# A change to a kernel

A Trainium2 kernel in Tile. Each change is traced through the code before it is run; then its result is given, and at the end why.

## The inputs

From the reference program:

~~~python
D_MODEL = 1024
BATCH = 1
SEQ = 512
DEPTH = 1
GRID_W = 64
CTX_LEN = 256
EPS = 1e-6
SSM_WIDTH = 512
SSM_GROUP = 16
SSM_GROUPS = SSM_WIDTH // SSM_GROUP
SSM_STATE = 64
DT_MIN = 1e-3
DT_MAX = 1e-1
MLA_HEADS = 8
QK_NOPE = 64
QK_ROPE = 32
QK_DIM = QK_NOPE + QK_ROPE
V_DIM = 64
Q_LORA = 384
KV_LORA = 256
ROPE_THETA = 10000.0
Q_BLOCK = 128
IN_SPLITS = (SSM_WIDTH, SSM_WIDTH + Q_LORA, SSM_WIDTH + Q_LORA + KV_LORA, SSM_WIDTH + Q_LORA + KV_LORA + QK_ROPE)
IN_COLS = IN_SPLITS[-1] + 2 * D_MODEL
N_EXPERTS = 16
EXPERT_FF = 2816
CAPACITY_FACTOR = 2
kernel_name = "hybrid_s5_mla_ec_moe_diffusion_block"
~~~

The reference program's inputs, by name, type and shape:

~~~text
x: float32 [1, 512, 1024]
c: float32 [1, 1024]
ctx: float32 [1, 256, 1024]
c_ctx: float32 [1024]
w_ada: float32 [1, 1024, 6144]
b_ada: float32 [1, 6144]
norm1_g: float32 [1, 1024]
norm2_g: float32 [1, 1024]
w_in: float32 [1, 1024, 3232]
q_a_g: float32 [1, 384]
w_qb: float32 [1, 384, 768]
kv_a_g: float32 [1, 256]
w_kvb: float32 [1, 256, 1024]
q_norm_g: float32 [1, 96]
k_norm_g: float32 [1, 96]
w_mla_o: float32 [1, 512, 1024]
ssm_lam_re: float32 [1, 2, 32, 64]
ssm_lam_im: float32 [1, 2, 32, 64]
ssm_log_dt: float32 [1, 2, 32]
ssm_b_re: float32 [1, 2, 32, 64, 16]
ssm_b_im: float32 [1, 2, 32, 64, 16]
ssm_c_re: float32 [1, 2, 32, 16, 64]
ssm_c_im: float32 [1, 2, 32, 16, 64]
ssm_d: float32 [1, 512]
w_glu: float32 [1, 512, 512]
b_glu: float32 [1, 512]
w_ssm_o: float32 [1, 512, 1024]
w_out: float32 [1, 1024, 1024]
w_router: float32 [1, 1024, 16]
w_e_gate: float32 [1, 16, 1024, 2816]
w_e_up: float32 [1, 16, 1024, 2816]
w_e_down: float32 [1, 16, 2816, 1024]
~~~

## The kernel

This version passes the check below. Parts that the changes do not touch are left out, as marked.

~~~python
import math
from contextlib import ExitStack
import concourse.bass as bass
import concourse.tile as tile
from concourse import mybir
from concourse._compat import with_exitstack
F32 = mybir.dt.float32
F32R = mybir.dt.float32r
I32 = mybir.dt.int32
U32 = mybir.dt.uint32
AF = mybir.ActivationFunctionType
ALU = mybir.AluOpType
AX = mybir.AxisListType
PSUM = bass.MemoryType.PSUM
DRAM = bass.MemoryType.DRAM
D = 1024
SEQ = 512
CTX = 256
L = 8
NCX = CTX // L
NXX = SEQ // L
NCH = NCX + NXX
NH = 8
NE = 16
CAP = 64
FF = 2816
EPS = 1e-6
# ... lines 28 to 30 left out
TWO_PI = 2.0 * math.pi
# ... lines 32 to 34 left out
RMAGIC = 12582912.0
GELU_C = math.sqrt(2.0 / math.pi)
PK = {}
# ... lines 38 to 44 left out
NPK = _off
NTRI = 193
NR, NL = 12, 7
RING = "rrrrlll" + "rrl" * 4
MARK = None
@with_exitstack
def hybrid_block(ctx: ExitStack, tc: tile.TileContext, A, out, dbg=None, stop=99):
    nc = tc.nc
    V, S, G, T = nc.vector, nc.scalar, nc.gpsimd, nc.tensor
    dma, dmr = nc.sync.dma_start, G.dma_start
    def pool(name, st=ctx, **kw):
        return st.enter_context(tc.tile_pool(name=name, bufs=kw.pop("bufs", 1), reuse_waits="tile", **kw))
    const = ctx.enter_context(tc.tile_pool(name="const", bufs=1))
    psw = ctx.enter_context(tc.tile_pool(name="psw", bufs=2, space=PSUM))
    psa = ctx.enter_context(tc.tile_pool(name="psa", bufs=2, space=PSUM))
    psg = ctx.enter_context(tc.tile_pool(name="psg", bufs=2, space=PSUM))
    dram = ctx.enter_context(tc.tile_pool(name="dram", bufs=1, space=DRAM))
    cur = {}
    def cst(name, shape, dt=F32, p="const"):
        return (const if p == "const" else cur[p]).tile(shape, dt, name=name, tag=name)
    def tl(p, name, shape, dt=F32):
        return cur[p].tile(shape, dt, name=name, tag=p)
    def sm(name, shape, dt=F32):
        return cur["sml"].tile(shape, dt, name=name, tag="sm")
    def pa(name, shape=(128, 512)):
        return psa.tile(list(shape), F32, name=name, tag="pa")
    def pg(name, shape=(128, 512)):
        return psg.tile(list(shape), F32, name=name, tag="pg")
    def pw(name, shape=(128, 2, 512)):
        return psw.tile(list(shape), F32, name=name, tag="pw")
    def dt_(name, shape, dt=F32):
        return dram.tile(shape, dt, name=name, tag=name)
    def tt(o, a, b, op, e=None):
        (e or V).tensor_tensor(o, a, b, op=op)
    def mul(o, a, b, e=None):
        tt(o, a, b, ALU.mult, e)
    def add(o, a, b, e=None):
        tt(o, a, b, ALU.add, e)
    def sub(o, a, b, e=None):
        tt(o, a, b, ALU.subtract, e)
    def ts(o, a, s1, s2=None, o0=ALU.mult, o1=ALU.add, e=None):
        if s2 is None:
            (e or V).tensor_scalar(o, a, s1, None, op0=o0)
        else:
            (e or V).tensor_scalar(o, a, s1, s2, op0=o0, op1=o1)
    def stt(o, a, s, b, o0, o1, e=None):
        (e or V).scalar_tensor_tensor(o, a, s, b, op0=o0, op1=o1)
    def split(src, hi, lo, scale=1.0, e=None):
        S.activation(hi, src, AF.Copy, scale=scale)
        if scale == 1.0:
            sub(lo, src, hi.bitcast(F32), e)
        else:
            stt(lo, src, scale, hi.bitcast(F32), ALU.mult, ALU.subtract, e)
    def mm3(o, a, b, first, last):
        T.matmul(o, a[0], b[0], start=first, stop=False)
        T.matmul(o, a[0], b[1], start=False, stop=False)
        T.matmul(o, a[1], b[0], start=False, stop=last)
    def rsqrt_g(o, v, shape):
        h = sm("rs_h", shape, I32)
        V.tensor_scalar(h, v.bitcast(I32), 1, None, op0=ALU.logical_shift_right)
        yield
        y = sm("rs_y", shape, I32)
        ts(y, h, -1.0, 1597463007.0)
        y = y.bitcast(F32)
        yield
        t = sm("rs_t", shape)
        for i in range(3):
            mul(t, y, y)
            yield
            stt(t, t, -0.5, v, ALU.mult, ALU.mult)
            yield
            stt(o if i == 2 else y, t, 1.5, y, ALU.add, ALU.mult)
            yield
    def rsqrt(o, v, shape):
        for _ in rsqrt_g(o, v, shape):
            pass
    MARK and MARK("const")
    pk = cst("pk", [128, NPK])
    dma(pk, A["pk"])
    def P(n):
        o, w = PK[n]
        return pk[:, o:o + w]
    ident = P("ident")
    ones = cst("ones", [128, 1])
    V.memset(ones, 1.0)
    acol = cst("acol", [128, 3, 4, 4, 2])
    msum = cst("msum", [128, 16])
    krt = cst("krt", [128, 6, 32])
    cur["sml"] = pool("sml", bufs=18)
    us = dt_("us", [4, 128, 8, 128])
    gs = dt_("gs", [16, 128, 512])
    kd = dt_("kd", [4, 128, 240])
    ys = dt_("ys", [128, 4, 512])
    kvd = dt_("kvd", [2, 128, 2, 768])
    qad = dt_("qad", [2, 128, 3, 512])
    win = A["w_in"].rearrange("(k p) n -> p k n", p=128)
    wada = A["w_ada"].rearrange("(k p) n -> p k n", p=128)
    sc2v = cst("sc2v", [128, 2, 8])
    scv = cst("scv", [128, 8, 2, 16])
    rows = {}
    ph1 = ctx.enter_context(ExitStack())
    ph1s = ctx.enter_context(ExitStack())
    for n, k in (("dt", 5), ("bt", 1), ("qq", 1), ("zz", 1), ("early", 1), ("ptmp", 2), ("bd", 1), ("kc", 1),
                 ("rt", 1), ("rr", 2), ("xc", 1), ("pt", 2), ("m4", 2), ("uu", 1), ("yb", 1)):
        cur[n] = pool(n, ph1s, bufs=k, side="right")
    cur["hxp"] = pool("hxp", ph1, bufs=5)
    def ada_part(p, k, w):
        for q in range(4):
            T.matmul(p[32 * q:32 * q + 32, :], scv[:, k].rearrange("p s n -> p (s n)"), w[q], start=(k == 0), stop=(k == 7))
    def ada_end(t, p, r):
        S.copy(r, p)
        pc = pg(f"adac{t}", (128, 4, 8))
        for b in range(4):
            T.matmul(pc[:, b, :], r[:, 128 * b:128 * b + 128], ident[:, 0:128:16], start=True, stop=True)
        bc = P("bada")[:, 16 * t:16 * t + 16].rearrange("p (q b) -> p q b", q=4)
        add(acol[:, t], pc.rearrange("p b (q s) -> p q b s", s=2), bc[:, :, :, None].to_broadcast([128, 4, 4, 2]))
        rows[t] = r
    def wada_src(t, kn, kh, q):
        return wada[:, kn * kh:kn * kh + kn, (4 * t + q) * 512:(4 * t + q + 1) * 512]
    MARK and MARK("prologue")
    pha = ph1.enter_context(ExitStack())
    for n, k in (("xx", 4), ("jk", 1)):
        cur[n] = pool(n, pha, bufs=k)
    man = ph1.enter_context(ExitStack())
    man.enter_context(tc.manual_schedule())
    xv = A["x"].rearrange("(c l) d -> c l d", l=L)
    cv = A["ctx"].rearrange("(c l) d -> c l d", l=L)
    X = []
    for j in range(4):
        t = tl("xx", f"X{j}", [NCH, 2, D])
        dma(t[0:NCX], cv[:, 2 * j:2 * j + 2, :])
        dma(t[NCX:NCH], xv[:, 2 * j:2 * j + 2, :])
        X.append(t)
    craw = cst("craw", [128, 2, 32, 16], p="early")
    dma(craw, A["ssm_c"])
    braw = tl("qq", "braw", [128, 2, 32, 16])
    dma(braw, A["ssm_b"])
    hc = tl("hxp", "hc", [128, 8, 256])
    wt = {}
    def wada_load(kh, tags):
        q = 0
        while q < 4:
            n, big = tags.pop(0)
            t = tl(n, f"wada{kh}{q}", [128, 2, 2, 512] if big else [128, 1, 2, 512])
            for i in range(1 + big):
                wt[kh, q] = t[:, i]
                dma(t[:, i], wada_src(0, 2, kh, q))
                q += 1
    wada_load(0, [("hxp", 1), ("hxp", 1)])
    wada_load(1, [("hxp", 1), ("hxp", 1)])
    wada_load(2, [("m4", 0), ("m4", 0), ("rr", 0), ("rr", 0)])
    S.activation(sc2v[:, 0], P("c"), AF.Silu)
    S.activation(sc2v[:, 1], P("cc"), AF.Silu)
    for s in range(2):
        V.tensor_copy(scv[:, :, s, :], sc2v[:, s, :, None].to_broadcast([128, 8, 16]))
    lre, lim = P("lre"), P("lim")
    W32 = [128, 32]
    def rr(*gs):
        gs = list(gs)
        while gs:
            for g in list(gs):
                if next(g, rr) is rr:
                    gs.remove(g)
    def late_by(n, g):
        for _ in range(n):
            yield
        yield from g
    def c32(name):
        return cst(name, W32, p="early")
    def expm1_parts(a, ex, em1):
        k = sm("ek", W32)
        ts(k, a, LOG2E, RMAGIC)
        yield
        ts(k, k, RMAGIC, -127.0, ALU.subtract, ALU.max)
        yield
        ts(k, k, 127.0, None, ALU.min)
        yield
        f = sm("ef", W32)
        stt(f, k, -LN2_HI, a, ALU.mult, ALU.add)
        yield
        stt(f, k, -LN2_LO, f, ALU.mult, ALU.add)
        yield
        t = sm("et", W32)
        ts(t, f, 1.0 / math.factorial(9))
        ki = sm("eki", W32, I32)
        ts(ki, k, 127.0, None, ALU.add)
        yield
        ks = sm("eks", W32, I32)
        V.tensor_scalar(ks, ki, 23, None, op0=ALU.logical_shift_left)
        s = ks.bitcast(F32)
        for n in range(8, 0, -1):
            stt(t, t, 1.0 / math.factorial(n), f, ALU.add, ALU.mult)
            yield
        mul(t, t, s)
        yield
        add(ex, t, s)
        if em1 is not None:
            stt(em1, s, -1.0, t, ALU.add, ALU.add)
        yield
    MARK and MARK("s5par")
    ssx = cst("ssx", [NCH, L])
    rstd = cst("rstd1", [NCH, L])
    for l in range(L):
        jk = tl("jk", "sqj", [NCH, D])
        S.activation(jk, X[l // 2][:, l % 2, :], AF.Square, accum_out=ssx[:, l:l + 1])
    dtv, za, zb = c32("dtv"), c32("za"), c32("zb")
    ex, em1 = c32("ex"), c32("em1")
    sh, ch, br, ab = c32("sh"), c32("ch"), c32("br"), c32("ab")
    sb, cb = c32("sb"), c32("cb")
    nre, nim = c32("nre"), c32("nim")
    def trig():
        mul(zb, lim, dtv)
        yield
        kk_ = sm("kk", W32)
        ts(kk_, zb, 1.0 / TWO_PI, RMAGIC)
        yield
        ts(kk_, kk_, RMAGIC, None, ALU.subtract)
        yield
        for cst_, src in ((P2_A, zb), (P2_B, br), (P2_C, br)):
            stt(br, kk_, -cst_, src, ALU.mult, ALU.add)
            yield
        ts(br, br, 0.5, math.pi / 2, ALU.mult, ALU.min)
        yield
        ts(br, br, -math.pi / 2, None, ALU.max)
        yield
        ts(ab, br, -1.0, None)
        yield
        tt(ab, ab, br, ALU.max)
        yield
        ts(ab, ab, -1.0, math.pi / 2, ALU.mult, ALU.add)
        yield
        ts(ab, ab, 0.0, None, ALU.max)
        yield
    def xnorm(hf):
        l0 = 4 * hf
        vx = sm("vx", [NCH, 4])
        ts(vx, ssx[:, l0:l0 + 4], 1.0 / D, EPS)
        yield
        yield from rsqrt_g(rstd[:, l0:l0 + 4], vx, [NCH, 4])
        for l in range(l0, l0 + 4):
            ts(X[l // 2][:, l % 2, :], X[l // 2][:, l % 2, :], rstd[:, l:l + 1])
            yield
    xt = []
    def xt_half(hf):
        if not hf:
            xt.extend([tl("pt", "xTa", [128, 4, 512]), tl("bt", "xTb", [128, 4, 512])])
        for kp in range(4):
            p = pw("xT")
            pv = p[:, :, 0:4 * NCH].rearrange("p k (l c) -> p k l c", l=4)
            k = 2 * kp
            for kk in range(2):
                for l in range(4):
                    lx = 4 * hf + l
                    T.transpose(pv[:, kk, l, :], X[lx // 2][:, lx % 2, 128 * (k + kk):128 * (k + kk) + 128],
                                ident[0:NCH, 0:NCH])
            S.copy(xt[k // 4][:, k % 4:k % 4 + 2, 256 * hf:256 * hf + 256].rearrange("p k (l c) -> p k l c", l=4),
                   pv[:, :, :, NCX:])
            V.tensor_copy(hc[:, k:k + 2, 128 * hf:128 * hf + 128].rearrange("p k (l c) -> p k l c", l=4),
                          pv[:, :, :, :NCX])
            for _ in range(4):
                yield
    def cmul(o, a, b, shape, mk=None, e=None):
        mk = mk or sm
        u, w = mk("cm_u", shape), mk("cm_w", shape)
        sh2 = [shape[0], 2] + shape[2:]
        mul(u, a, b[:, 0:1].to_broadcast(sh2), e)
        mul(w, a[:, ::-1], b[:, 1:2].to_broadcast(sh2), e)
        sub(o[:, 0], u[:, 0], w[:, 0], e)
        add(o[:, 1], u[:, 1], w[:, 1], e)
    def dtl(name, shape):
        return tl("dt", name, shape)
    def bcm(x, n):
        return x.to_broadcast([128, 2, n, 32])
# ... lines 318 to 340 left out
        yield
        for o, m0, rev in ((lt_, 0, 1), (lq, 1, 0)):
            for dr in range(2):
                src = lp[:, :, m0:m0 + 8].rearrange("p r m (g d q) -> p g d r q m", d=2, q=4)[:, :, dr]
                dst = o.rearrange("p r (g d q) m -> p g d r q m", d=2, q=4)[:, :, dr]
                for g in range(4):
                    V.tensor_copy(dst[:, g], src[:, g, :, :, ::-1] if dr == rev else src[:, g])
                    yield
            if o is lt_:
                ts(lt_[:, 1], lt_[:, 1], -1.0)
    def powers2():
        stt(sb, sh, 2.0, ch, ALU.mult, ALU.mult)
        yield
        mul(nim, ex, sb)
        yield
        V.tensor_copy(lp[:, 1, 1], nim)
        V.memset(lp[:, 0, 0], 1.0)
        V.memset(lp[:, 1, 0], 0.0)
        yield
        mul(r8, ex, ex)
        yield
        mul(r8, r8, r8)
        yield
        mul(r8, r8, r8)
        yield
    def rot():
        u, w = sm("nu", W32), sm("nw", W32)
        mul(u, cb, cb)
        mul(w, sb, sb)
        yield
        add(u, u, w)
        yield
        ts(u, u, -0.5, 1.5)
        yield
        mul(e8[:, 0, 0], cb, u)
        mul(e8[:, 0, 1], sb, u)
        yield
        for j in range(9):
            i, o = max(0, j - 3), max(0, j - 2)
            u, w = sm("nu", W32), sm("nw", W32)
            mul(u, e8[:, i, 1], e8[:, i, 1])
            mul(w, e8[:, i, 0], e8[:, i, 1])
            yield
            mul(e8[:, o, 0], e8[:, i, 0], e8[:, i, 0])
            yield
            sub(e8[:, o, 0], e8[:, o, 0], u)
            ts(e8[:, o, 1], w, 2.0, None)
            yield
    def bbar_g():
        inv, t1, t2 = sm("inv", W32), sm("t1", W32), sm("t2", W32)
        mul(t1, lre, lre)
        mul(t2, lim, lim)
        yield
        add(t1, t1, t2)
        yield
        V.reciprocal(inv, t1)
        yield
        mul(t1, nre, lre)
        mul(t2, nim, lim)
        yield
        add(t1, t1, t2)
        yield
        mul(qri[:, 0], t1, inv)
        yield
        mul(t1, nim, lre)
        mul(t2, nre, lim)
        yield
        sub(t1, t1, t2)
        yield
        mul(qri[:, 1], t1, inv)
        yield
        for h in range(2):
            hs_ = slice(16 * h, 16 * h + 16)
            cmul(bbar[:, :, hs_], braw[:, :, hs_], qri[:, :, hs_, None].to_broadcast([128, 2, 16, 16]), [128, 2, 16, 16], dtl)
            yield
    rr(expm1_parts(P("ldt"), dtv, None))
    mul(za, lre, dtv)
    rr(expm1_parts(za, ex, em1), trig(), late_by(5, xnorm(0)))
    S.activation(sh, br, AF.Sin)
    S.activation(ch, ab, AF.Sin)
    rr(xnorm(1), late_by(2, powers2()), late_by(2, powers()), late_by(8, xt_half(0)))
    wada_load(3, [("zz", 0), ("xc", 0), ("xx", 1)])
    pada = pg("ada0")
    for k in range(2):
        ada_part(pada, k, [wt[0, q][:, k] for q in range(4)])
    rr(xt_half(1), rot(), late_by(8, bbar_g()))
    for k in range(2, 8):
        ada_part(pada, k, [wt[k // 2, q][:, k % 2] for q in range(4)])
    PTs, RTs, MTs, BTs, Qs = {}, {}, {}, {}, {}
    SH = [128, 8, 8, 16]
    def lpb(t, ri, gb):
        return t[:, ri, 8 * gb:8 * gb + 8, :, None].to_broadcast(SH)
    def hb(z, ri, gb):
        return z[:, ri, 8 * gb:8 * gb + 8, None, :].to_broadcast(SH)
    def half(z, d):
        return z[:, 4 * d:4 * d + 4]
    def s5_P(gb):
        PT = tl("pt", "PT", [128, 2, 8, 8, 16])
        mul(PT[:, 0], hb(craw, 0, gb), lpb(lt_, 0, gb), G)
        for d in range(2):
            u = tl("ptmp", "pu", [128, 4, 8, 16])
            mul(u, half(hb(craw, 1, gb), d), half(lpb(lt_, 1, gb), d), G)
            add(half(PT[:, 0], d), half(PT[:, 0], d), u, G)
        mul(PT[:, 1], hb(craw, 0, gb), lpb(lt_, 1, gb), G)
        for d in range(2):
            u = tl("ptmp", "pu", [128, 4, 8, 16])
            mul(u, half(hb(craw, 1, gb), d), half(lpb(lt_, 0, gb), d), G)
            sub(half(PT[:, 1], d), half(PT[:, 1], d), u, G)
        PTs[gb] = PT
    def s5_Q(gb):
        Q = tl("qq", "Q", [128, 2, 8, 8, 16])
        for ri in range(2):
            mul(Q[:, ri], hb(bbar, 0, gb), lpb(lq, ri, gb))
            for d in range(2):
                u = tl("dt", "qu", [128, 4, 8, 16])
                mul(u, half(hb(bbar, 1, gb), d), half(lpb(lq, 1 - ri, gb), d))
                tt(half(Q[:, ri], d), half(Q[:, ri], d), u, ALU.add if ri else ALU.subtract)
        Qs[gb] = Q
    def s5_B(gb):
        Q = Qs[gb]
        BT = tl("bt", "BT", [128, 2, 8, 128])
        for dr in range(2):
            for ri in range(2):
                p = pa("pbt", (128, 4, 128))
                for q in range(4):
                    T.transpose(p[:, q, :], Q[:, ri, 4 * dr + q].rearrange("p m h -> p (m h)"), ident)
                S.copy(BT[:, ri, 4 * dr:4 * dr + 4, :], p)
        BTs[gb] = BT
    def s5_bd(gb):
        cs = slice(8 * gb, 8 * gb + 8)
        S.copy(bd[0:64, :, :, 0:16], bbar[0:64, :, cs])
        S.copy(bd[64:128, :, :, 16:32], bbar[64:128, :, cs])
    def s5_K(gb):
        PT = PTs[gb]
        p = pa("pkc2", (128, 2, 8, 16))
        for dr in range(2):
            for ri in range(2):
                for q in range(4):
                    T.matmul(p[32 * q:32 * q + 32, dr], bd[:, ri, 4 * dr + q, :], PT[:, ri, 4 * dr + q],
                             start=(ri == 0), stop=(ri == 1))
        kc = tl("kc", "kc", [128, 15, 16])
        V.tensor_copy(kc[:, 8:15], p[:, 0, 1:8])
        V.tensor_copy(kc[:, 0:7], p[:, 1, 0:7])
        k7 = sm("k7", [128, 16])
        V.tensor_copy(k7, p[:, 0, 0])
        add(k7, k7, p[:, 1, 7])
        stt(kc[:, 7], P("hmask"), P("sd")[:, gb:gb + 1], k7, ALU.mult, ALU.add)
        dma(kd[gb], kc.rearrange("p j h -> p (j h)"))
        M = tl("m4", "M", [128, 4, 2, 128])
        kt = kd[gb]
        for l in range(8):
            dma(M[16 * l:16 * l + 16],
                bass.AP(tensor=kt.tensor, offset=kt.offset + (7 - l) * 16,
                        ap=[[240, 16], [32 * 240, 4], [16 * 240, 2], [1, 128]]))
        MTs[gb] = M
    def s5_R(gb):
        cs = slice(8 * gb, 8 * gb + 8)
        R = tl("rr", "R", [128, 2, 8, NCH])
        G.memset(R[:, 0, :, 0:1], 1.0)
        G.memset(R[:, 1, :, 0:1], 0.0)
        G.tensor_copy(R[:, :, :, 1:2], e8[:, 0, :, cs, None])
        n, j = 2, 1
        while n < NCH:
            e = min(n, NCH - n)
            cmul(R[:, :, :, n:n + e], R[:, :, :, 0:e], e8[:, j, :, cs, None].to_broadcast([128, 2, 8, e]), [128, 2, 8, e],
                 lambda nm, s: tl("ptmp", nm, s), G)
            n, j = n + e, j + 1
        RTs[gb] = R
    bd = tl("bd", "bd", [128, 2, 8, 32])
    G.memset(bd, 0.0)
    s5_P(0)
    s5_R(0)
    pha.close()
    for n, k in (("uf", 1), ("sq", 3), ("gt", 3), ("kr", 1), ("ws", 2), ("raw", 4)):
        cur[n] = pool(n, ph1, bufs=k)
    order = [(f, b) for f, bs in (("u", range(4)), ("g", (0, 1)), ("kv", (0,)), ("g", (2, 3, 4)), ("kv", (1,)),
                                  ("g", (5, 6, 7)), ("q", (0, 1)), ("g", (8, 9)), ("q", (2,)), ("g", range(10, 16)))
             for b in bs]
    base = {"u": 0, "q": 512, "kv": 896, "g": 1184}
    wins, preps = [], {}
    nxt = {"load": 0, "prep": 0}
    def win_load():
        if nxt["load"] < len(order):
            f, b = order[nxt["load"]]
            nxt["load"] += 1
            w = tl("raw", f"win_{f}{b}", [128, 8, 128])
            c = base[f] + 128 * b
            dma(w, win[:, :, c:c + 128])
            wins.append(w)
    def win_prep():
        if nxt["prep"] < len(order):
            fb = order[nxt["prep"]]
            nxt["prep"] += 1
            raw = wins.pop(0)
            ws = tl("ws", "ws", [128, 2, 8, 128], F32R)
            split(raw, ws[:, 0], ws[:, 1])
            preps[fb] = ws, raw
            if fb[0] not in ("u", "kv"):
                win_load()
    for _ in range(4):
        win_load()
    wkr = tl("kr", "wkr", [128, 8, 32])
    dma(wkr, win[:, :, 1152:1184])
    ada_end(0, pada, tl("dt", "adar0", [128, 512]))
    ab1 = cst("ab1", [128, 2, 8, 2])
    c0 = acol[:, 0].rearrange("p (u q) b s -> p u (q b) s", u=2)
    V.tensor_copy(ab1[:, 1], c0[:, 0])
    stt(ab1[:, 0], c0[:, 1], 1.0, P("g1n")[:, :, None].to_broadcast([128, 8, 2]), ALU.add, ALU.mult)
    hx = [[tl("hxp", f"hx{i}{j}", [128, 4, 512], F32R) for j in range(2)] for i in range(2)]
    for k in range(8):
        x = xt[k // 4][:, k % 4, :]
        hi, lo = [hx[i][k // 4][:, k % 4, :] for i in range(2)]
        S.activation(hi, x, AF.Identity, scale=ab1[:, 0, k, 0:1], bias=ab1[:, 1, k, 0:1])
        S.activation(hc[:, k, :], hc[:, k, :], AF.Identity, scale=ab1[:, 0, k, 1:2], bias=ab1[:, 1, k, 1:2])
        h = tl("gt", "hxf", [128, 512])
        ts(h, x, ab1[:, 0, k, 0:1], ab1[:, 1, k, 0:1])
        sub(lo, h, hi.bitcast(F32))
        if k == 0:
            win_prep()
    MARK and MARK("u")
    def hxs(k, tok=slice(0, 512)):
        return [hx[i][k // 4][:, k % 4, tok] for i in range(2)]
    def win_block(f, b):
        ws, raw = preps.pop((f, b))
        p = pg("px")
        for k in range(8):
            mm3(p, [ws[:, i, k, :] for i in range(2)], hxs(k), k == 0, k == 7)
        return p, raw
    def ctx_block(raw):
        p = pg("pc", (128, 256))
        for k in range(8):
            T.matmul(p, raw[:, k, :], hc[:, k, :], start=(k == 0), stop=(k == 7))
        return p
    def f_u(gb):
        p, raw = win_block("u", gb)
        pc = ctx_block(raw)
        win_load()
        return p, pc
    def u_out(gb, p, pc):
        uf = tl("uf", "uf", [128, 8, 128])
        S.copy(uf[:, :, NCX:NCH], p.rearrange("p (l c) -> p l c", l=8))
        pcv = pc.rearrange("p (l c) -> p l c", l=8)
        V.tensor_copy(uf[:, :, 0:NCX], pcv)
        V.tensor_copy(uf[:, :, NCH:128], pcv)
        dma(us[gb], uf)
    later = []
    def sumsq(sq, o, first):
        n = o.shape[1]
        p = pa("pss", (128, n))
        for t in range(n):
            T.matmul(p[:, t:t + 1], sq[:, 128 * t:128 * t + 128], ones, start=True, stop=True)
        if first:
            V.tensor_copy(o, p)
        else:
            add(o, o, p)
    def f_kv(b):
        p, raw = win_block("kv", b)
        pc = ctx_block(raw)
        win_load()
        sq = tl("sq", "kvsq", [128, 768])
        S.activation(sq[:, 0:512], p, AF.Square)
        S.activation(sq[:, 512:768], pc, AF.Square)
        g = P("kvag")[:, b:b + 1]
        o = [tl("sq", "kvo", [128, 768], F32R) for _ in range(2)]
        for c, x in ((slice(0, 512), p), (slice(512, 768), pc)):
            S.activation(o[0][:, c], x, AF.Copy, scale=g)
            stt(o[1][:, c], x, g, o[0][:, c].bitcast(F32), ALU.mult, ALU.subtract)
        for i in range(2):
            dma(kvd[i, :, b], o[i].bitcast(F32))
        later.append((sq, msum[:, 0:6], b == 0))
    def f_q(b):
        p, raw = win_block("q", b)
        sq = tl("gt", "qsq", [128, 512])
        S.activation(sq, p, AF.Square)
        g = P("qag")[:, b:b + 1]
        o = [tl("gt", "qao", [128, 512], F32R) for _ in range(2)]
        S.activation(o[0], p, AF.Copy, scale=g)
        stt(o[1], p, g, o[0].bitcast(F32), ALU.mult, ALU.subtract)
        for i in range(2):
            dma(qad[i, :, b], o[i].bitcast(F32))
        later.append((sq, msum[:, 8:12], b == 0))
    def f_kr():
        px = pg("pkr")
        pc = pg("pkc", (128, 256))
        for r in range(2):
            for i in range(2):
                for q in range(4):
                    k = 4 * r + q
                    T.matmul(px[32 * q:32 * q + 32, :], wkr[:, k, :], hxs(k)[i].bitcast(F32),
                             start=(r == 0 and i == 0), stop=(r == 1 and i == 1))
            for q in range(4):
                k = 4 * r + q
                T.matmul(pc[32 * q:32 * q + 32, :], wkr[:, k, :], hc[:, k, :], start=(r == 0), stop=(r == 1))
        kr4 = tl("sq", "kr4", [128, 768])
        V.tensor_copy(kr4[:, 0:512], px)
        V.tensor_copy(kr4[:, 512:768], pc)
        pk_ = pa("pkrt", (128, 6, 32))
        for t in range(6):
            T.matmul(pk_[:, t, :], kr4[:, 128 * t:128 * t + 128], P("stack"), start=True, stop=True)
        V.tensor_copy(krt, pk_)
    def f_gate(b):
        p, _ = win_block("g", b)
        gt = tl("gt", "gt", [128, 512])
        S.activation(gt, p, AF.Tanh, scale=0.5)
        dma(gs[b], gt)
    def s5_U(gb):
        U = tl("uu", "U", [128, 8, 128])
        ut = us[gb]
        for l in range(8):
            dma(U[16 * l:16 * l + 16],
                bass.AP(tensor=ut.tensor, offset=ut.offset + l * 128, ap=[[1024, 16], [16 * 1024, 8], [1, 128]]))
        rt = tl("rt", "rt", [128, 8, NCH])
        S.copy(rt, r8[:, 8 * gb:8 * gb + 8, None].to_broadcast([128, 8, NCH]))
        G.memset(rt[:, :, 0:1], 0.0)
        return U, rt
    def s5_V(gb, U, rt):
        BT, R = BTs[gb], RTs[gb]
        z = tl("zz", "z", [128, 2, 8, NCH])
        for dr in range(2):
            p = pw("pv")
            pv = p[:, :, 0:4 * NCH].rearrange("p r (q c) -> p r q c", q=4)
            for ri in range(2):
                for q in range(4):
                    for g2 in range(2):
                        uu = U[:, 4 * g2 + q]
                        uu = uu[:, 0:NCH] if dr == 0 else uu[:, 127:NCX - 1:-1]
                        T.matmul(pv[64 * g2:64 * g2 + 64, ri, q, :], BT[:, ri, 4 * dr + q, 64 * g2:64 * g2 + 64], uu,
                                 start=True, stop=True)
            ds_ = slice(4 * dr, 4 * dr + 4)
            for ri in range(2):
                a = tl("dt", "za_", [128, 4, NCH])
                b = tl("dt", "zb_", [128, 4, NCH])
                mul(a, pv[:, ri], R[:, 0, ds_])
                mul(b, pv[:, 1 - ri], R[:, 1, ds_])
                tt(z[:, ri, ds_], a, b, ALU.subtract if ri else ALU.add)
        for ri in range(2):
            zf = z[:, ri].rearrange("p a c -> p (a c)")
            V.tensor_tensor_scan(zf, rt.rearrange("p a c -> p (a c)"), zf, 0.0, op0=ALU.mult, op1=ALU.add)
        Xc = tl("xc", "Xc", [128, 2, 8, NXX])
        lo, hi = NCX - 1, NCH - 1
        for ri in range(2):
            a, b = tl("dt", "xa_", [128, 8, NXX]), tl("dt", "xb_", [128, 8, NXX])
            mul(a, z[:, ri, :, lo:hi], R[:, 0, :, lo:hi])
            mul(b, z[:, 1 - ri, :, lo:hi], R[:, 1, :, lo:hi])
            op = ALU.add if ri else ALU.subtract
            tt(Xc[:, ri, 0:4], a[:, 0:4], b[:, 0:4], op)
            tt(Xc[:, ri, 4:8], a[:, 4:8, ::-1], b[:, 4:8, ::-1], op)
        return Xc
    def s5_Y(gb, U, Xc):
        PT, M = PTs[gb], MTs[gb]
        py = pa("py", (128, 4, 128))
        for q in range(4):
            for g2 in range(2):
                T.matmul(py[64 * g2:64 * g2 + 64, q, :], U[:, 4 * g2 + q, NCX:NCH], M[:, q, g2, :], start=True, stop=False)
            for dr in range(2):
                for ri in range(2):
                    for g2 in range(2):
                        gs_ = slice(64 * g2, 64 * g2 + 64)
                        xx = Xc[gs_, ri, 4 * dr + q, :]
                        T.matmul(py[gs_, q, :], xx, PT[gs_, ri, 4 * dr + q].rearrange("p m h -> p (m h)"),
                                 start=False, stop=(dr == 1 and ri == 1))
        yb = tl("yb", "yb", [128, 8, 4, 16])
        S.copy(yb, py.rearrange("p q (l h) -> p l q h", l=8))
        return yb
    def s5_T(gb, yb):
        pt = pa("pyT", (128, 8, 64))
        for l in range(8):
            for g2 in range(2):
                gs_ = slice(64 * g2, 64 * g2 + 64)
                T.matmul(pt[gs_, l, :], yb[gs_, l].rearrange("p q h -> p (q h)"), ident[gs_, gs_], start=True, stop=True)
        y = pt.rearrange("p l c -> p (l c)")
        t = tl("gt", "gl", [128, 512])
        S.activation(t, y, AF.Square)
        return t, y
    def s5_out(gb, t, y):
        ts(t, t, 0.044715, 1.0)
        mul(t, t, y)
        S.activation(t, t, AF.Tanh, scale=GELU_C)
        yo = tl("gt", "yo", [128, 512])
        stt(yo, t, 1.0, y, ALU.add, ALU.mult)
        dma(ys[:, gb], yo)
    MARK and MARK("s5+gates")
    ff = {"g": f_gate, "kv": f_kv, "q": f_q}
    fill = [fb for fb in order if fb[0] != "u"]
    def run_late():
        while later:
            sumsq(*later.pop(0))
    def fill_one():
        f, b = fill.pop(0)
        n = list(later)
        ff[f](b)
        for x in n:
            later.remove(x)
            sumsq(*x)
    win_prep()
    s5_Q(0)
    o = f_u(0)
    win_prep()
    u_out(0, *o)
    us_ = {0: s5_U(0)}
    o = f_u(1)
    s5_B(0)
    win_prep()
    u_out(1, *o)
    o = f_u(2)
    s5_bd(0)
    s5_K(0)
    s5_P(1)
    s5_R(1)
    win_prep()
    u_out(2, *o)
    o = f_u(3)
    win_prep()
    u_out(3, *o)
    for gb in range(4):
        U, rt = us_.pop(gb)
        Xc = s5_V(gb, U, rt)
        fill_one()
        fill_one()
        win_prep()
        win_prep()
        if gb < 3:
            s5_Q(gb + 1)
        yb = s5_Y(gb, U, Xc)
        if gb < 3:
            us_[gb + 1] = s5_U(gb + 1)
            s5_bd(gb + 1)
        if gb < 2:
            s5_P(gb + 2)
            s5_R(gb + 2)
        fill_one()
        t, y = s5_T(gb, yb)
        run_late()
        s5_out(gb, t, y)
        win_prep()
        if gb == 1:
            f_kr()
        fill_one()
        if gb < 3:
            s5_K(gb + 1)
            s5_B(gb + 1)
            win_prep()
    ph1s.close()
    cur["b8r"] = pool("b8r", bufs=NR, side="right")
    def b8(name, shape, dt=F32, r="r"):
        return tl("b8" + r, name, shape, dt)
    def m4(name, shape, dt=F32):
        return tl("m4", name, shape, dt)
    def l2(name, shape, dt=F32):
        return tl("l2", name, shape, dt)
    def wload(name, k0, kn, c0, cn):
        w = b8(name, [128, kn, cn])
        dma(w, A[name].rearrange("(k p) n -> p k n", p=128)[:, k0:k0 + kn, c0:c0 + cn])
        return w
    def wsplit(w, kn, n):
        s = b8("ws", [128, 2, kn, n], F32R)
        split(w, s[:, 0], s[:, 1])
        return s
    wkv = b8("wkv", [128, 2, 1024])
    dma(wkv, A["w_kvb"].rearrange("(k p) n -> p k n", p=128))
    kvs = [b8("kvs", [128, 2, 768], F32R) for _ in range(2)]
    for i in range(2):
        dmr(kvs[i], kvd[i].bitcast(F32R))
    yg = b8("yg", [128, 4, 512])
    dma(yg, ys)
    wgl = wload("w_glu", 0, 4, 0, 512)
    wkvs = [b8("wkvs", [128, 2, 1024], F32R) for _ in range(2)]
    ysp, gsp = [], []
    sst = {}
    def t_wkv():
        split(wkv, wkvs[0], wkvs[1])
    def t_wg():
        sst["wg"] = [wsplit(wgl[:, :, 256 * i:256 * i + 256], 4, 256) for i in range(2)]
    def t_ysp(j):
        s = b8("ysp", [128, 2, 2, 512], F32R)
        split(yg[:, 2 * j:2 * j + 2], s[:, 0], s[:, 1])
        for i in range(2):
            ysp.append([s[:, 0, i], s[:, 1, i]])
    gr = P("grope").rearrange("p (a e) -> p a e", a=4)
    rc = P("rcos").rearrange("p (t e) -> p t e", t=4)
    rs = P("rsin").rearrange("p (t e) -> p t e", t=4)
    ck = cst("ck", [128, 2, 6, 32])
    cq = cst("cq", [128, 2, 4, 32])
    for o, g0 in ((cq, 0), (ck, 2)):
        mul(o[:, 0, 0:4], rc, gr[:, g0, None, :].to_broadcast([128, 4, 32]))
        mul(o[:, 1, 0:4], rs, gr[:, g0 + 1, None, :].to_broadcast([128, 4, 32]))
    V.tensor_copy(ck[:, 0, 4:6], gr[:, 2, None, :].to_broadcast([128, 2, 32]))
    V.memset(ck[:, 1, 4:6], 0.0)
    qsc = cst("qsc", [128, 1])
    V.memset(qsc, 96.0 ** -0.5)
# ... lines 831 to 855 left out
    tail = [(), (t_wkv,), (t_wg,), (t_ysp, 0), (t_ysp, 1)]
    while fill:
        win_prep()
        fill_one()
        f = tail.pop(0) if tail else ()
# ... lines 861 to 867 left out
    for n, k in (("l2", 5), ("m4", 6), ("b8l", NL)):
        cur[n] = pool(n, bufs=k)
    MARK and MARK("kv")
    vt = [b8(f"v{i}", [128, 3, 512], r="rl"[i]) for i in range(2)]
    kT = [b8(f"kT{i}", [96, 2, 768], r="l") for i in range(4)]
    def f_k(t0, n_=2):
        pss = []
        ssk = sm("ssk", [128, n_, 8])
        for t in range(t0, t0 + n_):
# ... lines 877 to 886 left out
            ts(ssk[:, t - t0], ssk[:, t - t0], r2[:, t:t + 1], sskr[:, t:t + 1])
            S.activation(vt[t // 3][:, t % 3, :].rearrange("p (h e) -> p h e", h=8), pf[:, :, 64:128], AF.Copy,
                         scale=rkv[:, t:t + 1])
        yield
# ... lines 891 to 904 left out
        for t in range(t0, t0 + n_):
            for n in range(2):
# ... lines 907 to 909 left out
                for hh in range(2):
                    S.copy(kT[2 * n + hh][:, :, 128 * t:128 * t + 128], p[:, 2 * hh:2 * hh + 2])
        yield
    qst = {}
    def f_qw():
# ... lines 915 to 922 left out
        s2 = b8("wqs", [128, 2, 3, 256], F32R)
        split(w1, s1[0], s1[1], e=G)
        split(w2, s2[:, 0], s2[:, 1], e=G)
        qst["w"] = [s1, [s2[:, 0], s2[:, 1]]]
        qst["a"] = qas
        qst["T"] = [b8(f"qT{i}", [96, 4, 512]) for i in range(2)]
    def f_qt(t0, n_=2):
# ... lines 930 to 962 left out
        for t in range(t0, t0 + n_):
            for n in range(2):
                p = pa("pqt", (96, 4, 128))
                for h in range(4):
                    T.transpose(p[:, h, :], qts[t - t0][:, 4 * n + h, :], ident)
                S.activation(qst["T"][n][:, :, 128 * t:128 * t + 128], p, AF.Copy, scale=qsc[0:96])
        yield
    def f_glu(b):
        p = pg("pglu")
        c = (128 * b) % 256
        for k in range(4):
            mm3(p, [sst["wg"][b // 2][:, i, k, c:c + 128] for i in range(2)], ysp[k], k == 0, k == 3)
        t = l2("glt", [128, 512])
        S.activation(t, p, AF.Tanh, scale=0.25, bias=bh[:, b:b + 1])
        stt(t, t, 1.0, yg[:, b], ALU.add, ALU.mult)
        if b % 2 == 0:
            sst["gsp"] = b8("gsp", [128, 2, 2, 512], F32R, "l")
        gsp.append([sst["gsp"][:, i, b % 2] for i in range(2)])
        split(t, gsp[b][0], gsp[b][1], scale=0.25)
    mres = []
    def f_wss(b):
        if b % 4 == 0:
            sst["wso"] = wload("w_ssm_o", 0, 4, 128 * b, 512)
        c = 256 * ((b % 4) // 2)
        sst["nws"] = wsplit(sst["wso"][:, :, c:c + 256], 4, 256)
    def f_sso(b):
        if b % 4 == 0:
            mres.append(b8("mres", [128, 4, 512]))
        if b % 2 == 0:
            sst["wss"] = sst["nws"]
        if b % 2 == 1 and b < 7:
            f_wss(b + 1)
        c = 128 * (b % 2)
# ... lines 996 to 998 left out
        g1 = l2("g1", [128, 512])
        dma(g1, gs[b])
        stt(mres[b // 4][:, b % 4, :], g1, 1.0, p, ALU.add, ALU.mult)
    def step(g, *fs):
        next(g, None)
        for f in fs:
            f[0](*f[1:])
    def run(*fs):
        for f in fs:
            f[0](*f[1:])
# ... lines 1009 to 1027 left out
    qT = qst["T"]
    MARK and MARK("attention")
    asp = []
    wt = {}
    def wada_tiles(g):
        wt[g] = [b8("wada", [128, 4, 512]) for _ in range(4)]
        for q in range(4):
            dma(wt[g][q], wada_src(1 + g // 2, 4, g % 2, q))
    wada_tiles(0)
    for hp in range(4):
        pT = []
        for hh in range(2):
# ... lines 1040 to 1043 left out
            for t in range(4):
# ... lines 1045 to 1058 left out
                for kt_ in range(6):
                    T.transpose(p2[:, kt_] if kt_ < 4 else p3[:, kt_ - 4], pr[:, 128 * kt_:128 * kt_ + 128], ident)
                S.copy(pTx[:, :, 128 * t:128 * t + 128], p2)
                V.tensor_copy(pTc[:, :, 128 * t:128 * t + 128], p3)
        po = pg("po")
# ... lines 1064 to 1071 left out
        asp.append([asp_[:, i, hp % 2] for i in range(2)])
        S.copy(asp[hp][0], po)
        sub(asp[hp][1], po, asp[hp][0].bitcast(F32))
        ta = 1 + hp // 2
        if hp % 2 == 0:
# ... lines 1077 to 1081 left out
        if hp % 2:
            ada_end(ta, pd, l2(f"adar{ta}", [128, 512]))
        if hp == 1:
            g1bc = cst("g1bc", [128, 1024], p="late")
# ... lines 1086 to 1092 left out
        if hp == 3:
# ... lines 1094 to 1104 left out
            stt(ab2[:, 0], acol[:, 2, 0:2, :, 0].rearrange("p q b -> p (q b)"), 1.0, P("g2n"), ALU.add, ALU.mult)
    MARK and MARK("merge")
    mh = [[b8(f"mT{i}{j}", [128, 4, 512], F32R, "l") for i in range(2)] for j in range(2)]
    mh = [[mh[j][i] for j in range(2)] for i in range(2)]
    for b in range(8):
# ... lines 1110 to 1118 left out
        g2 = l2("g2", [128, 512])
        dma(g2, gs[8 + b])
        stt(g2, g2, 1.0, p2, ALU.add, ALU.mult)
        add(g2, g2, mres[b // 4][:, b % 4, :])
        split(g2, mh[0][b // 4][:, b % 4, :], mh[1][b // 4][:, b % 4, :])
    MARK and MARK("output project")
    wo = {}
    for n in range(2):
        for kh in range(2):
            w = wload("w_out", 4 * kh, 4, 512 * n, 512)
            s = [b8("wos", [128, 4, 512], F32R) for _ in range(2)]
            split(w, s[0], s[1], e=G)
            wo[kh, n] = s
    wr = cst("wr", [128, 8, 16], p="late")
# ... lines 1133 to 1152 left out
    for n in range(2):
        for t in range(4):
# ... lines 1155 to 1166 left out
            xt_ = l2("xmT", [128, 4, 128])
            S.copy(xt_, p2)
            prt = pa("prt", (128, 16))
            for k in range(4):
# ... lines 1171 to 1193 left out
            for i in range(2):
                dma(ov[2 * t + i], xm[64 * i:64 * i + 64])
            S.activation(xm, xm, AF.Copy, scale=rs2)
    MARK and MARK("expert choice")
    av = aff
    for r in range(8):
# ... lines 1200 to 1216 left out
    mul(slot, sel, p)
    MARK and MARK("experts")
    if stop < 1:
        return
# ... lines 1221 to 1223 left out
    def ring(name, shape):
        nring[0] += 1
        return b8(name, shape, r=RING[(nring[0] - 1) % (NR + NL)])
    def gather(e):
# ... lines 1228 to 1235 left out
        xg = l2("xg", [128, 512])
        S.copy(xg, px)
        pt_ = pa("pxt", (128, 4, 2, 64))
        for b in range(4):
# ... lines 1240 to 1255 left out
    for e in range(NE):
# ... lines 1257 to 1261 left out
        def load_gu(f0, fn):
            r = []
            kn = 2048 // fn
            for w, nm in ((wg, "wg"), (wu, "wu")):
                for k0 in range(0, 8, kn):
                    t = ring(nm, [128, kn, fn])
                    dma(t, w[:, k0:k0 + kn, f0:f0 + fn])
                    r += [t[:, k] for k in range(kn)]
            return r
        def load_d(f0, fn):
            r = []
            for b in range(f0 // 128, (f0 + fn) // 128, 2):
                t = ring("wd", [128, 2, 1024])
                dma(t, wd[:, b:b + 2, :])
                r += [t[:, 0], t[:, 1]]
            return r
        def hidden(wt_, fn):
# ... lines 1279 to 1289 left out
            hT = l2("hT", [128, 4, 64])
            S.copy(hT[:, :n], ph[:, :n])
            return hT
        def down(hT, td, f0):
            for b, w in enumerate(td):
                for h in range(2):
                    T.matmul(po[64 * h:64 * h + 64, :], hT[:, b, :], w[:, 512 * h:512 * h + 512],
                             start=(f0 == 0 and b == 0), stop=(f0 + 128 * b == FF - 128))
        if e < NE - 1:
            for f0, fn in chunks:
# ... lines 1300 to 1315 left out
def layout(inputs):
# ... lines 1317 to 1320 left out
    def put(n, v):
        o, w = PK[n]
        pk[:v.shape[0], o:o + w] = v
    def cols(v):
        return np.ascontiguousarray(v.reshape(-1, 128).T)
    def ssm(v):
        rest = v.shape[3:]
        v = v.reshape((2, 4, 2, 4, 64) + rest)
        v = np.moveaxis(v, (2, 4, 1, 0, 3), (0, 1, 2, 3, 4))
        return np.ascontiguousarray(v).reshape((128, 32) + rest)
# ... lines 1331 to 1358 left out
    put("hmask", np.tile(np.eye(16, dtype=f32), (8, 1)))
    put("stack", np.tile(np.eye(32, dtype=f32), (4, 1)))
    def ct(v):
        return ssm(np.swapaxes(v, -1, -2))
# ... lines 1363 to 1374 left out
def kernel(**inputs):
# ... lines 1376 to 1382 left out
    for name, a in layout(inputs).items():
        arrays["in_" + name] = a
        args[name] = nc.dram_tensor("in_" + name, a.shape, _mybir.dt.from_np(a.dtype), kind="ExternalInput").ap()
    out = nc.dram_tensor("out_0", (SEQ, D), F32, kind="ExternalOutput").ap()
# ... lines 1387 to 1391 left out
~~~

## The check

Each version is built for the chip and then run in the instruction-level simulator with its race detector on. The run must end, and the outputs must be finite and agree with the reference within bounds. A version can fail by a data race, a semaphore race, a deadlock, NaN or inf, wrong values, a read of memory that it has not written, or a refusal by the build. The simulator fills memory that was never written with NaN and refuses most reads of bytes that still belong to an earlier tile. Tile gives a tile its slot at its first write; tiles of one tag take their slots in the order in which the code first writes them, while other ready work may be reordered; a deadlock over slots is found when the kernel is built.

## Change 1, to the kernel above

~~~diff
--- before.py
+++ after.py
@@ -151,8 +151,10 @@
     def ada_part(p, k, w):
         for q in range(4):
             T.matmul(p[32 * q:32 * q + 32, :], scv[:, k].rearrange("p s n -> p (s n)"), w[q], start=(k == 0), stop=(k == 7))
-    def ada_end(t, p, r):
+    def ada_end(t, p, r, then=None):
         S.copy(r, p)
+        if then:
+            then()
         pc = pg(f"adac{t}", (128, 4, 8))
         for b in range(4):
             T.matmul(pc[:, b, :], r[:, 128 * b:128 * b + 128], ident[:, 0:128:16], start=True, stop=True)
@@ -199,12 +201,14 @@
         V.tensor_copy(scv[:, :, s, :], sc2v[:, s, :, None].to_broadcast([128, 8, 16]))
     lre, lim = P("lre"), P("lim")
     W32 = [128, 32]
-    def rr(*gs):
+    def rr(*gs, n=1000):
         gs = list(gs)
-        while gs:
+        while gs and n:
+            n -= 1
             for g in list(gs):
                 if next(g, rr) is rr:
                     gs.remove(g)
+        return gs
     def late_by(n, g):
         for _ in range(n):
             yield
@@ -423,7 +427,7 @@
     pada = pg("ada0")
     for k in range(2):
         ada_part(pada, k, [wt[0, q][:, k] for q in range(4)])
-    rr(xt_half(1), rot(), late_by(8, bbar_g()))
+    gens = rr(xt_half(1), rot(), late_by(8, bbar_g()), n=30)
     for k in range(2, 8):
         ada_part(pada, k, [wt[k // 2, q][:, k % 2] for q in range(4)])
     PTs, RTs, MTs, BTs, Qs = {}, {}, {}, {}, {}
@@ -533,15 +537,18 @@
             nxt["prep"] += 1
             raw = wins.pop(0)
             ws = tl("ws", "ws", [128, 2, 8, 128], F32R)
-            split(raw, ws[:, 0], ws[:, 1])
+            S.activation(ws[:, 0], raw, AF.Copy)
             preps[fb] = ws, raw
+            if fb == ("u", 0):
+                return
+            sub(ws[:, 1], raw, ws[:, 0].bitcast(F32))
             if fb[0] not in ("u", "kv"):
                 win_load()
     for _ in range(4):
         win_load()
     wkr = tl("kr", "wkr", [128, 8, 32])
     dma(wkr, win[:, :, 1152:1184])
-    ada_end(0, pada, tl("dt", "adar0", [128, 512]))
+    ada_end(0, pada, tl("dt", "adar0", [128, 512]), win_prep)
     ab1 = cst("ab1", [128, 2, 8, 2])
     c0 = acol[:, 0].rearrange("p (u q) b s -> p u (q b) s", u=2)
     V.tensor_copy(ab1[:, 1], c0[:, 0])
@@ -556,7 +563,9 @@
         ts(h, x, ab1[:, 0, k, 0:1], ab1[:, 1, k, 0:1])
         sub(lo, h, hi.bitcast(F32))
         if k == 0:
-            win_prep()
+            ws, raw = preps["u", 0]
+            sub(ws[:, 1], raw, ws[:, 0].bitcast(F32))
+    rr(*gens)
     MARK and MARK("u")
     def hxs(k, tok=slice(0, 512)):
         return [hx[i][k // 4][:, k % 4, tok] for i in range(2)]
~~~

### Trace

1. The diff, hunk by hunk.
 - `ada_end` gains `then=None`, called after `S.copy(r, p)`. It touches no new buffer itself.
 - `rr` gains `n=1000`, counts rounds down, and returns the unfinished generators.
 - `rr(xt_half(1), rot(), late_by(8, bbar_g()))` becomes `gens = rr(..., n=30)`. It touches `xt`, `hc`, `e8`, `qri`, `bbar`, and tags `sm`, `dt`, `pw`.
 - `win_prep` replaces `split` by `S.activation(ws[:, 0], raw, AF.Copy)` plus `sub(ws[:, 1], ...)`, with an early return for `("u", 0)`. It touches tags `ws` and `raw`.
 - `ada_end(0, ...)` passes `win_prep`.
 - In the `hx` loop, `k == 0` now emits only the `sub` for the low half of `("u", 0)`.
 - `rr(*gens)` is added after the `hx` loop.

2. The `then` hook. `ada_end(0, pada, tl("dt", "adar0", ...), win_prep)` emits `S.copy(r, p)`, then the callback, then the four matmuls reading `r`. Does the callback need anything not yet emitted? `wins.pop(0)` needs an entry, and four `win_load()` calls came before, so `win_u0` is there with its DMA emitted. `tl("ws", ...)` takes the first of two `ws` slots. The pool `ws` was opened after `pha.close()`, above this line. Other calls, `ada_end(ta, pd, l2(...))`, have `then=None` and skip it. The hook is sound.

3. The split of `win_prep`. On the first call, `fb == ("u", 0)`: ScalarE writes `ws[:, 0]` as F32R, `preps` is set, and the function returns. The skipped `win_load()` was not called for `u` before either, because of `if fb[0] not in ("u", "kv")`. The low half is written by `ws, raw = preps["u", 0]` and `sub(ws[:, 1], raw, ws[:, 0].bitcast(F32))` at `k == 0`. Is it written before its reader? The reader is `win_block("u", 0)` inside `f_u(0)`, which comes after the loop and after the next `win_prep()`. `preps.pop` happens only there, so the lookup finds the key. For later blocks the two operations are those of `split` with `scale == 1.0` and `e=None`, the `sub` on VectorE. The operands (fp32 SBUF in, F32R SBUF out) are the former ones. This closes.

4. The bounded `rr`. `while gs and n: n -= 1` gives exactly 30 rounds for `n=30`. In each round every live generator gets one `next`. The r-th `next` emits the code in front of the r-th `yield`.

 `xt_half(1)`: four `kp` trips with four yields each, 16 in all, so it ends in round 17. All of `xt` and `hc` is written by then.

 `late_by(8, bbar_g())`: 8 yields, then `bbar_g` yields after t1/t2, add, reciprocal, two muls, add, `qri[:, 0]`, two muls, sub, `qri[:, 1]`, and twice in the `h` loop. That is 11, for a total of 19, so it ends in round 20. `bbar` is complete.

5. `rot()`. Before its loop: yield 1 after the two muls, 2 after `add(u, u, w)`, 3 after `ts(u, u, -0.5, 1.5)`, 4 after the two muls into `e8[:, 0, :]`. Then `for j in range(9)` has three yields per trip, so trip j holds yields 4+3j+1 to 4+3j+3.
 - j=0: yields 5, 6, 7, with i=0, o=0.
 - j=3: yields 14, 15, 16, with i=0, o=1.
 - j=8: yields 29, 30, 31, with i=5, o=6.

 In trip 8, round 29 emits `mul(u, ...)` and `mul(w, ...)`. Round 30 emits `mul(e8[:, 6, 0], e8[:, 5, 0], e8[:, 5, 0])`. The pair `sub(e8[:, 6, 0], e8[:, 6, 0], u)` and `ts(e8[:, 6, 1], w, 2.0, None)` stands in front of yield 31 and would need round 31. With 30 rounds it is not emitted. `gens` therefore holds `rot` with that pair pending.

6. Is the pair needed before `rr(*gens)`? Between the two calls stand `s5_P(0)` and `s5_R(0)`. `s5_P(0)` reads `craw` and `lt_` only. `s5_R(0)` reads `e8[:, j, :, cs, None]` in its loop with NCH = 32 + 64 = 96:
 - n=2, j=1, e=2
 - n=4, j=2
 - n=8, j=3
 - n=16, j=4
 - n=32, j=5, e=32
 - n=64, j=6, e=min(64, 32)=32

 The last trip therefore reads `e8[:, 6, :, 0:8]`. In `cmul`, `b[:, 0:1]` reads `e8[:, 6, 0]` and `b[:, 1:2]` reads `e8[:, 6, 1]`.

7. Does something else write those bytes first? Of the printed code, only `rot` writes `e8`; `powers2` writes `lp` and `r8`. The first statement to write `e8[:, 6, 1]` is the pending `ts`, which is emitted after `s5_R(0)`, after the `hx` loop. The allocation of `e8` and the body of `powers` are in the partly left-out lines, so an initial write there is not visible. Tile orders accesses by the code's emission order: a write emitted later becomes a write-after-read against the `s5_R(0)` read, not its producer. So GpSimd's `mul(w, a[:, ::-1], b[:, 1:2]...)` for n=64 reads never-written bytes, NaN in the simulator. `mul(u, ...)` uses the square without the subtraction, which would also be wrong.

8. Where this goes: `sub(o[:, 0], ...)` and `add(o[:, 1], ...)` place the result in `R[:, :, :, 64:96]` of group 0. `s5_V(0)` multiplies `pv` by `R` over all 96 columns, so the fault reaches `z`, `Xc` and the output if it is not stopped earlier.

9. Remaining: the pending pair's `u` and `w` from tag `sm` (18 slots). Do other `sm` tiles recycle them before the late `rr`? `s5_P`, `s5_R`, the window loads and the `hx` loop take none (`s5_R` passes a `ptmp` maker to `cmul`), so both still belong to `rot`. `s5_R(1)` and later ones read `e8[:, 6]` after the late pair and are unaffected. No cyclic slot wait arises, since no new `sm` tile is taken in this span.

10. Weighing. The hook and the split of `win_prep` hold. The bound of 30 is one round short for `rot`, and `s5_R(0)` reads `e8[:, 6, 1]` before its only printed writer, on every schedule. The forecast is a read of memory never written, met first at the last doubling of `s5_R(0)`. NaN on the way is its consequence and the nearest alternative label.

Verdict before the run: it reads memory that it has not written, or goes out of bounds (chance of passing: 4 in 100).

### Result

The version read memory that it had not written, or went out of bounds.

~~~text
RuntimeError: Attempt to read data for sbuf tensor e8_219 (id: 55) accessed memory that's uninitialized
~~~

## Trying a fix

Steps 5 to 7 found it: the message's `e8_219` is `e8`, whose entry 6 `s5_R(0)` reads before the pair held back by `n=30` is emitted. The repair must emit that pair first; resuming `gens` before `s5_R(0)` does so and keeps the bound.

~~~diff
--- before.py
+++ after.py
@@ -514,4 +514,5 @@
     G.memset(bd, 0.0)
     s5_P(0)
+    rr(*gens)
     s5_R(0)
     pha.close()
@@ -566,5 +567,4 @@
             ws, raw = preps["u", 0]
             sub(ws[:, 1], raw, ws[:, 0].bitcast(F32))
-    rr(*gens)
     MARK and MARK("u")
     def hxs(k, tok=slice(0, 512)):
~~~

The resumed `rot` emits `sub` and `ts` for `e8[:, 6]` ahead of the last doubling, so Tile orders GpSimd's reads after them. No `sm` tile is taken in between, and no slot or pool is added. `bbar` was complete by round 20, so nothing else is pending. The hook and the split `win_prep` remain as traced; the main risk is a fault in them or in left-out lines that the first error hid. Chance of passing: 94 in 100.

The patched version passed the check.

The run confirms that, with the pair emitted before `s5_R(0)`, the check passes, the hook and the divided `win_prep` included; no chip ran it. The patch cures the fault: the writes now precede their reader. It gives up holding the pair back past the `hx` loop, and keeps it behind the later `ada_part` calls and `s5_P(0)`. By the count, `n=31` would also mend it, untested.

## Why change 1 failed

The deciding rule comes from Python and Tile, not from the chip: a generator's lines after its last reached `yield` are not emitted, and Tile takes dependencies from emission order. Before the change, the unbounded `rr` drained `rot` ahead of `s5_R(0)`. A chip (not run) would be harmed: group 0's `R[:, :, :, 64:96]` would use stale bytes and an unsubtracted square.

The trace in hindsight. Steps 5 to 7 decided it, and they hold. The recount agrees: `xt_half(1)` has 16 yields, the delayed `bbar_g` 8 + 11 = 19, `rot` 4 + 27 = 31.

Step 7 left open whether a left-out line writes `e8` earlier. The message shows that something in `e8` was still unwritten when read. It names no element, so entry 6 rests on the count, and the pass after moving only the resumption bears it out. The NaN spread of step 8 was not seen, since the simulator stopped at the read.

Steps 2 and 3 cleared the early `win_prep` and the divided split, and the patched version keeps both. No second fault showed.

To carry over. When a generator that was drained is bounded to a fixed number of rounds, count its yields against the bound and list the statements behind the last one reached; then check that everything emitted before the resumption, here the last doubling of `s5_R(0)`, reads none of their outputs and overwrites nothing that they still read or have to leave in place.
